# A change to a kernel

A Trainium2 kernel in Tile for eight cores. Each change is traced through the code before it is run; then its result is given, and at the end why.

## The inputs

From the reference program:

~~~python
D_MODEL = 1024
BATCH = 1
SEQ = 2048
DEPTH = 1
GRID_W = 64
CTX_LEN = 256
SSD_HEAD_DIM = 64
D_SSD = D_MODEL
SSD_HEADS = D_SSD // SSD_HEAD_DIM
D_STATE = 128
D_CONV = 5
CHUNK = 128
D_POOL = D_MODEL
POOL_WINDOWS = (2, 4, 8, 16)
N_POOL_GROUPS = len(POOL_WINDOWS)
POOL_GROUP_DIM = D_POOL // N_POOL_GROUPS
D_MIX = D_SSD + D_POOL
D_XBC = D_SSD + 2 * D_STATE
D_IN_PROJ = D_SSD + D_XBC + 2 * SSD_HEADS + D_POOL
D_FF = ((8 * D_MODEL // 3 + 255) // 256) * 256
DEEPNORM_ALPHA = (2 * DEPTH) ** 0.25
DEEPNORM_BETA = (8 * DEPTH) ** -0.25
LN_EPS = 1e-5
kernel_name = 'hybrid_ssd_pool_deepnorm_dit_block'
_first_inputs = setup_float32
_narrow_inputs = setup_float32
~~~

The reference program's inputs, by name, type and shape, before any split over the cores:

~~~text
x: bfloat16 [1, 2048, 1024]
c: bfloat16 [1, 1024]
ctx: bfloat16 [1, 256, 1024]
c_ctx: bfloat16 [1024]
emb_ln_g: bfloat16 [1024]
emb_ln_b: bfloat16 [1024]
w_ada: bfloat16 [1, 1024, 6144]
b_ada: bfloat16 [1, 6144]
in_proj: bfloat16 [1, 1024, 3360]
conv_w: bfloat16 [1, 5, 1280]
conv_b: bfloat16 [1, 1280]
dt_bias: bfloat16 [1, 2, 16]
a_log: bfloat16 [1, 2, 16]
d_skip: bfloat16 [1, 16]
ssd_norm_g: bfloat16 [1, 1024]
pool_w: bfloat16 [1, 4, 256, 256]
pool_scale: bfloat16 [1, 1024]
w_out: bfloat16 [1, 2048, 1024]
ln1_g: bfloat16 [1, 1024]
ln1_b: bfloat16 [1, 1024]
w_gate: bfloat16 [1, 1024, 2816]
w_up: bfloat16 [1, 1024, 2816]
w_down: bfloat16 [1, 2816, 1024]
ln2_g: bfloat16 [1, 1024]
ln2_b: bfloat16 [1, 1024]
~~~

## The kernel

This version passes the check below.

~~~python
import contextlib
import numpy as np
import ml_dtypes
import concourse.bass as bass
import concourse.tile as tile
from concourse import mybir
from concourse.kernels.custom_comms.mesh import tile_mesh_allgather_device, tile_mesh_alltoall_device
BF = mybir.dt.bfloat16
F32 = mybir.dt.float32
ACT = mybir.ActivationFunctionType
ALU = mybir.AluOpType
G8 = [list(range(8))]
ALPHA = 2.0 ** 0.25
EPS = 1e-5
AX = ("core_a", "core_b", "hbm")
ENG = mybir.EngineType
def input_shard_spec():
    return {
        "w_ada": (None, None, AX),
        "b_ada": (None, AX),
    }
def _consts():
    k = np.arange(128)[:, None]
    j = np.arange(128)[None, :]
    ident = (k == j)
    cb = np.concatenate([ident, k <= j, k >= j, k > j, k < j, np.ones((128, 128))], axis=1)
    cb = cb.astype(ml_dtypes.bfloat16)
    rows, cols = 32, 64
    ftab = np.zeros((8, 128, 32 + 64 + 4 + 16), np.float32)
    band = np.zeros((8, 128, 9, 128), np.float32)
    for r in range(8):
        h = (2, 4, 8, 16)[r // 2] // 2
        nr = np.minimum(np.arange(rows) + h, rows) - np.maximum(np.arange(rows) - h, 0)
        nq = np.minimum(np.arange(cols) + h, cols) - np.maximum(np.arange(cols) - h, 0)
        ftab[r, :, 0:32] = 1.0 / nr
        ftab[r, :, 32:96] = 1.0 / nq
        ftab[r, :, 96:98] = 0.0 if r == 0 else 1.0
        ftab[r, :, 98:100] = 0.0 if r == 7 else 1.0
        ftab[r, :, 100:116] = -(nr[:, None] * nq[None, :]).reshape(16, 128).T
        for e in range(9):
            dr = (k // 64) - (2 * (e - 4) + j // 64)
            dc = (k % 64) - (j % 64)
            band[r, :, e, :] = (dr >= -h) & (dr < h) & (dc >= -h) & (dc < h)
    band = band.reshape(8, 128, 1152).astype(ml_dtypes.bfloat16)
    return cb, ftab, band
class Sub:
    def __init__(self, pool, name, lo, hi, bufs=1):
        self.pool, self.name, self.off, self.hi, self.bufs, self.at = pool, name, lo, hi, bufs, {}
    def tile(self, shape, dt, name, tag=None):
        key = tag or name
        if key not in self.at:
            n = 4 if dt == F32 else 2
            for d in shape[1:]:
                n *= d
            self.at[key] = self.off
            self.off += self.bufs * ((n + 31) // 32 * 32)
            assert self.off <= self.hi, (self.name, name, self.off, self.hi)
        return self.pool.tile(shape, dt, name=name, tag=self.name + "_" + key, bufs=self.bufs, offset=self.at[key])
def kernel(tc, ins, outs):
    with tc.block(schedule_with_timeline_sim=True):
        _body(tc, ins, outs)
def _body(tc, ins, outs):
    nc = tc.nc
    out = outs[0]
    V, S, P, T, D = nc.vector, nc.scalar, nc.gpsimd, nc.tensor, nc.sync
    cb_np, ftab_np, band_np = _consts()
    cb_d = nc.inline_tensor(cb_np, "k_cb")
    ft_d = nc.inline_tensor(ftab_np, "k_ft")
    bd_d = nc.inline_tensor(band_np, "k_bd")
    pid = D.partition_id()
    pidv = V.partition_id()
    def gate(later, earlier):
        tc.add_manual_dep(later.ins, earlier.ins.name,
                          mybir.DependencyInfo(mybir.DependencyClass.Sync, mybir.DependencyReason.DATA), reason="order")
    def nosync(later, earlier):
        tc.add_manual_dep(later.ins, earlier.ins.name,
                          mybir.DependencyInfo(mybir.DependencyClass.NoSync, mybir.DependencyReason.DATA), reason="order")
    st = contextlib.ExitStack()
    with st:
        ar = st.enter_context(tc.sbuf_pool(name="ar", bufs=1))
        ps = st.enter_context(tc.psum_pool(name="ps", bufs=8))
        K = 1024
        O_WG = 23 * K
        O_S1 = O_WG + 8 * K
        O_S1R = O_S1 + 42 * K
        O_L1 = O_S1R + K
        O_L1R = O_L1 + 60 * K
        O_PL = O_L1R + 8 * K
        O_IG = O_PL + 22 * K + 512
        TOP = O_IG + 43 * K
        per = Sub(ar, "per", 0, O_WG)
        wgp = Sub(ar, "wgp", O_WG, O_S1)
        s1p = Sub(ar, "s1", O_S1, O_S1R)
        s1r = Sub(ar, "s1r", O_S1R, O_L1, 2)
        e1p = Sub(ar, "e1", O_L1, O_PL)
        l1p = Sub(ar, "l1", O_L1, O_L1R)
        l1r = Sub(ar, "l1r", O_L1R, O_PL, 2)
        plp = Sub(ar, "pl", O_PL, O_IG)
        l1x = Sub(ar, "l1x", O_L1, O_L1 + 9 * K)
        igp = Sub(ar, "ig", O_IG, TOP)
        wop = Sub(ar, "wop", TOP - 32 * K, TOP)
        s2a = Sub(ar, "s2a", O_PL, TOP - 32 * K - 5 * K)
        s2b = Sub(ar, "s2b", TOP - 32 * K - 5 * K, TOP - 32 * K, 2)
        wg2 = Sub(ar, "wg2", O_S1 + 44 * K, O_S1 + 76 * K, 4)
        s2r = Sub(ar, "s2r", O_S1 + 76 * K, O_S1 + 82 * K, 2)
        s2q = Sub(ar, "s2q", O_S1 + 82 * K, O_PL)
        s2p = Sub(ar, "s2", O_S1, O_S1 + 44 * K)
        def psum(dt=F32, tag="pt"):
            n = 512 if dt == F32 else 1024
            return ps.tile([128, n], dt, name=tag, tag=tag, bufs=2 if tag == "fl" else 3)
        rows1 = e1p.tile([128, 128], BF, name="rows1")
        rows2 = e1p.tile([128, 128], BF, name="rows2")
        cb = per.tile([128, 768], BF, name="cb")
        xt = e1p.tile([128, 2, 1024], BF, name="xt")
        D.dma_start(out=rows1[0:8, :], in_=ins["c"][0, :].rearrange("(k p) -> k p", p=128))
        S.dma_start(out=rows1[8:16, :], in_=ins["c_ctx"][:].rearrange("(k p) -> k p", p=128))
        S.dma_start(out=rows1[32:38, :], in_=ins["b_ada"][0].rearrange("(k p) -> k p", p=128))
        S.dma_start(out=rows1[16:24, :], in_=ins["emb_ln_g"][:].rearrange("(k p) -> k p", p=128))
        S.dma_start(out=rows1[24:32, :], in_=ins["emb_ln_b"][:].rearrange("(k p) -> k p", p=128))
        D.dma_start(out=cb[:], in_=cb_d[:, :])
        wada = e1p.tile([128, 8, 768], BF, name="wada")
        wv = ins["w_ada"][0].rearrange("(k p) n -> p k n", p=128)
        xv = ins["x"][0, bass.ds(pid * 256, 256), :].rearrange("(t p) d -> p t d", p=128)
        D.dma_start(out=wada[:, :, 0:384], in_=wv[:, :, 0:384])
        D.dma_start(out=xt[:, 0, :], in_=xv[:, 0, :])
        D.dma_start(out=wada[:, :, 384:768], in_=wv[:, :, 384:768])
        D.dma_start(out=xt[:, 1, :], in_=xv[:, 1, :])
        xh = e1p.tile([4, 1024], BF, name="xh")
        D.dma_start(out=xh[0:2, :], in_=ins["x"][0, bass.ds((pid * 256 + 2046) % 2048, 2), :])
        D.dma_start(out=xh[2:4, :], in_=ins["x"][0, bass.ds((pid * 256 + 256) % 2048, 2), :])
        ipv = ins["in_proj"][0].rearrange("(k p) n -> p k n", p=128)
        NW = 3 * 128 + 256 + 32
        wr = e1p.tile([128, 8, NW], BF, name="wr")
        cx = e1p.tile([128, 2, 1024], BF, name="cx")
        D.dma_start(out=wr[:, :, 384:672], in_=ipv[:, :, 2048:2336])
        P.dma_start(out=rows2[0:8, :], in_=ins["ln1_g"][0].rearrange("(k p) -> k p", p=128))
        P.dma_start(out=rows2[8:16, :], in_=ins["ln1_b"][0].rearrange("(k p) -> k p", p=128))
        P.dma_start(out=rows2[16:24, :], in_=ins["ssd_norm_g"][0].rearrange("(k p) -> k p", p=128))
        P.dma_start(out=rows2[24:32, :], in_=ins["pool_scale"][0].rearrange("(k p) -> k p", p=128))
        cwv = ins["conv_w"][0]
        P.dma_start(out=rows2[32:42, :], in_=cwv[:, 1024:1280].rearrange("k (b p) -> k b p", p=128))
        P.dma_start(out=rows2[42:44, :], in_=ins["conv_b"][0, 1024:1280].rearrange("(b p) -> b p", p=128))
        D.dma_start(out=rows2[44:49, :], in_=cwv[:, bass.ds(pid * 128, 128)])
        D.dma_start(out=rows2[49:50, :], in_=ins["conv_b"][0:1, bass.ds(pid * 128, 128)])
        ftab = s1p.tile([128, 116], F32, name="ftab")
        D.dma_start(out=ftab[:], in_=ft_d[bass.ds(pid, 1), :, :].rearrange("o p f -> p (o f)"))
        dtb = s1p.tile([128, 32], BF, name="dtb")
        P.dma_start(out=dtb[:], in_=ins["dt_bias"][:, :, :].rearrange("o d h -> o (d h)").to_broadcast([128, 32]))
        D.dma_start(out=cx[:], in_=ins["ctx"][0].rearrange("(t p) d -> p t d", p=128))
        alog = s1p.tile([128, 2, 2], BF, name="alog")
        dsk = s1p.tile([128, 1], BF, name="dsk")
        late = []
        late.append(D.dma_start(out=wr[:, :, 0:128], in_=ipv[:, :, bass.ds(pid * 128 + 1024, 128)]))
        late.append(D.dma_start(out=wr[:, :, 256:384], in_=ipv[:, :, bass.ds(pid * 128 + 2336, 128)]))
        late.append(D.dma_start(out=wr[:, :, 128:256], in_=ipv[:, :, bass.ds(pid * 128, 128)]))
        for d_ in range(2):
            late.append(D.dma_start(out=alog[:, d_, :], in_=ins["a_log"][0, d_:d_ + 1, bass.ds(pid * 2, 2)].to_broadcast([128, 2])))
        for h in range(2):
            late.append(D.dma_start(out=dsk[64 * h:64 * h + 64, :], in_=ins["d_skip"][0:1, bass.ds(pid * 2 + h, 1)].to_broadcast([64, 1])))
        ident = cb[:, 0:128]
        Uin = cb[:, 128:256]
        Lin = cb[:, 256:384]
        Mgt = cb[:, 384:512]
        Mlt = cb[:, 512:640]
        ones = cb[:, 640:768]
        eps2 = per.tile([128, 2], F32, name="eps2")
        V.memset(eps2[:, 0:1], EPS)
        V.memset(eps2[:, 1:2], -0.5)
        pt = psum(BF)
        T.transpose(pt[:, 0:38], rows1[0:38, :], ident[0:38, 0:38])
        colv = per.tile([128, 88], F32, name="colv")
        V.tensor_copy(colv[:, 0:38], pt[:, 0:38])
        embg, embb = colv[:, 16:24], colv[:, 24:32]
        sig = e1p.tile([128, 16], F32, name="sig")
        S.activation(sig[:], colv[:, 0:16], ACT.Exp, scale=-1.0)
        V.tensor_scalar(out=sig[:], in0=sig[:], scalar1=1.0, scalar2=None, op0=ALU.add)
        V.reciprocal(sig[:], sig[:])
        silc = e1p.tile([128, 2, 8], BF, name="silc")
        V.tensor_tensor(silc[:].rearrange("p a b -> p (a b)"), colv[:, 0:16], sig[:], op=ALU.mult)
        pt = psum()
        for b in range(6):
            for k in range(8):
                T.matmul(pt[:, 2 * b:2 * b + 2], wada[:, k, b * 128:(b + 1) * 128], silc[:, :, k], start=(k == 0), stop=(k == 7))
        modo = e1p.tile([128, 6, 2], F32, name="modo")
        mo_i = V.tensor_tensor(modo[:], pt[:, 0:12].rearrange("p (a b) -> p a b", b=2),
                               colv[:, 32:38].unsqueeze(2).broadcast_to([128, 6, 2]), op=ALU.add)
        mods = per.tile([128, 8, 12], F32, name="mods")
        tile_mesh_allgather_device(tc, mods[:], modo[:].rearrange("p a b -> p (a b)"), "R p f -> S p R f", replica_groups=G8, stream="m")
        def rstd(dst, var, np_):
            V.tensor_scalar(out=dst, in0=var, scalar1=EPS, scalar2=None, op0=ALU.add)
            P.tensor_tensor(dst, dst, eps2[0:np_, 1:2], op=ALU.pow)
        def ln_stats(x_ap, np_, mv, pool, nm):
            stt = pool.tile([128, 2, 6], F32, name="st_" + nm, tag="lnst")
            V.bn_stats(stt[0:np_, 0, :], x_ap[:, 0:512])
            V.bn_stats(stt[0:np_, 1, :], x_ap[:, 512:1024])
            V.bn_aggr(mv[0:np_, 0:2], stt[0:np_, :, :])
            rstd(mv[0:np_, 2:3], mv[0:np_, 1:2], np_)
        ownh = e1p.tile([128, 8, 4], BF, name="ownh")
        ownc = e1p.tile([128, 2, 8, 128], BF, name="ownc")
        xn = e1p.tile([128, 2, 1024], BF, name="xn")
        xg = igp.tile([128, 2, 8, 8, 128], BF, name="xg")
        for t in range(2):
            mv = s1r.tile([128, 3], F32, name="mv")
            ln_stats(xt[:, t, :], 128, mv, s1r, f"x{t}")
            V.tensor_scalar(out=xn[:, t, :], in0=xt[:, t, :], scalar1=mv[:, 0:1], scalar2=mv[:, 2:3], op0=ALU.subtract, op1=ALU.mult)
            pt = psum(BF)
            for k in range(8):
                T.transpose(pt[:, k * 128:(k + 1) * 128], xn[:, t, k * 128:(k + 1) * 128], ident)
            pv = pt[:].rearrange("p (k t) -> p k t", k=8)
            S.copy(ownc[:, t, 0:4, :], pv[:, 0:4, :])
            own_i = V.tensor_copy(ownc[:, t, 4:8, :], pv[:, 4:8, :])
        for t in range(2):
            tile_mesh_allgather_device(tc, xg[:, t].rearrange("p r k t -> p r (k t)"), ownc[:, t].rearrange("p k t -> p (k t)"), "R p f -> S p R f", replica_groups=G8, stream=f"x{t}")
        for n_, i in enumerate(late):
            gate(i, mo_i if n_ == 0 else own_i)
        m6 = mods[:].rearrange("p r (b c) -> p (r b) c", c=2)
        def mod(j, c):
            return m6[:, 8 * j:8 * j + 8, c]
        pt = psum(BF)
        T.transpose(pt[:, 0:50], rows2[0:50, :], ident[0:50, 0:50])
        V.tensor_copy(colv[:, 38:88], pt[:, 0:50])
        dg = s1p.tile([128, 3, 5, 128], BF, name="dg")
        for k in range(5):
            V.tensor_scalar(out=dg[:, 0, k, :], in0=ident, scalar1=colv[:, 70 + 2 * k:71 + 2 * k], scalar2=None, op0=ALU.mult)
            V.tensor_scalar(out=dg[:, 1, k, :], in0=ident, scalar1=colv[:, 71 + 2 * k:72 + 2 * k], scalar2=None, op0=ALU.mult)
            S.activation(dg[:, 2, k, :], ident, ACT.Copy, scale=colv[:, 82 + k:83 + k])
        mv = s1r.tile([128, 3], F32, name="mv")
        ln_stats(xh[:], 4, mv, s1r, "xh")
        xhn = e1p.tile([4, 1024], BF, name="xhn")
        V.tensor_scalar(out=xhn[:], in0=xh[:], scalar1=mv[0:4, 0:1], scalar2=mv[0:4, 2:3], op0=ALU.subtract, op1=ALU.mult)
        pt = psum(BF, "fl")
        for k in range(8):
            T.transpose(pt[:, k * 4:k * 4 + 4], xhn[:, k * 128:(k + 1) * 128], ident[0:4, 0:4])
        pv = pt[:, 0:32].rearrange("p (k t) -> p k t", k=8)
        V.tensor_copy(ownh[:], pv)
        def modvec(c, nm):
            g = per.tile([128, 8], F32, name="mg" + nm)
            s = per.tile([128, 8], F32, name="ms" + nm)
            V.scalar_tensor_tensor(out=g[:], in0=mod(1, c), scalar=1.0, in1=embg, op0=ALU.add, op1=ALU.mult)
            V.scalar_tensor_tensor(out=s[:], in0=mod(1, c), scalar=1.0, in1=embb, op0=ALU.add, op1=ALU.mult)
            V.tensor_tensor(s[:], s[:], mod(0, c), op=ALU.add)
            return g, s
        gx, sx = modvec(0, "x")
        sxb = e1p.tile([128, 8], BF, name="sxb")
        V.tensor_copy(sxb[:], sx[:])
        wp = igp.tile([128, 8, NW], BF, name="wp")
        for k in range(8):
            V.tensor_scalar(out=wp[:, k, 384:672], in0=wr[:, k, 384:672], scalar1=gx[:, k:k + 1], scalar2=None, op0=ALU.mult)
        bcol = s1p.tile([128, 5], F32, name="bcol")
        def colbias(i, c0, after=None):
            pt = psum(F32, "fl")
            cs = []
            for k in range(8):
                m_i = T.matmul(pt[:, 0:1], wr[:, k, c0:c0 + 128], sxb[:, k:k + 1], start=(k == 0), stop=(k == 7))
                if after is not None:
                    nosync(m_i, after)
                cs.append(m_i)
            V.tensor_copy(bcol[:, i:i + 1], pt[:, 0:1])
            return cs
        colbias(2, 384)
        colbias(3, 512)
        pt = psum()
        for k in range(8):
            T.matmul(pt[0:1, 0:32], sxb[:, k:k + 1], wr[:, k, 640:672], start=(k == 0), stop=(k == 7))
        brow = s1p.tile([1, 32], BF, name="brow")
        V.tensor_copy(brow[:], pt[0:1, 0:32])
        NS = 8 * 128 + 128
        sndt = s1p.tile([128, NS // 2], F32, name="sndt")
        snd = sndt[:].bitcast(BF)
        pre = e1p.tile([128, 2, 260], BF, name="pre")
        emask = ftab[:, 96:100]
        BCt = e1p.tile([128, 2, 256], BF, name="BCt")
        for b in range(2):
            pt = psum(F32, "stp")
            for k in range(8):
                T.matmul(pt[:, 0:256].rearrange("p (a b) -> p a b", a=2), wp[:, k, 384 + 128 * b:512 + 128 * b], ownc[:, :, k, :], start=(k == 0), stop=(k == 7))
            for k in range(8):
                T.matmul(pt[:, 256:260], wp[:, k, 384 + 128 * b:512 + 128 * b], ownh[:, k, :], start=(k == 0), stop=(k == 7))
            S.activation(pre[:, b, 2:258], pt[:, 0:256], ACT.Identity, bias=bcol[:, 2 + b:3 + b])
            V.tensor_scalar(out=pre[:, b, 0:2], in0=pt[:, 256:258], scalar1=bcol[:, 2 + b:3 + b], scalar2=emask[:, 0:1], op0=ALU.add, op1=ALU.mult)
            V.tensor_scalar(out=pre[:, b, 258:260], in0=pt[:, 258:260], scalar1=bcol[:, 2 + b:3 + b], scalar2=emask[:, 2:3], op0=ALU.add, op1=ALU.mult)
        pt = psum()
        for t in range(2):
            for k in range(8):
                T.matmul(pt[:, t * 32:t * 32 + 32], ownc[:, t, k, :], wp[:, k, 640:672], start=(k == 0), stop=False)
            T.matmul(pt[:, t * 32:t * 32 + 32], ones[0:1, :], brow[:, :], start=False, stop=True)
        V.tensor_tensor(sndt[:, 512:576].rearrange("p (a b) -> p a b", a=2), pt[:, 0:64].rearrange("p (a b) -> p a b", a=2),
                        dtb[:].unsqueeze(1).broadcast_to([128, 2, 32]), op=ALU.add)
        for b in range(2):
            pt = psum(F32, "stp")
            for k in range(5):
                T.matmul(pt[:, 0:256], dg[:, b, k, :], pre[:, b, k:k + 256], start=(k == 0), stop=(k == 4))
            S.activation(BCt[:, b, :], pt[:, 0:256], ACT.Silu, bias=colv[:, 80 + b:81 + b])
        V.tensor_copy(snd[:, 0:256], BCt[:, 1, :])
        pt = psum(BF)
        for t in range(2):
            T.transpose(pt[:, t * 128:(t + 1) * 128], BCt[:, 0, t * 128:(t + 1) * 128], ident)
        S.copy(snd[:, 256:512], pt[:, 0:256])
        pt = psum(F32, "stp")
        for t in range(2):
            T.matmul(pt[:, t * 128:(t + 1) * 128], BCt[:, 0, t * 128:(t + 1) * 128], BCt[:, 1, t * 128:(t + 1) * 128], start=True, stop=True)
        sv = snd[:, 512:1024].rearrange("p (c d f) -> p c d f", c=2, d=2)
        for d_ in range(2):
            V.tensor_tensor(sv[:, :, d_, :], pt[:, 0:256].rearrange("p (c f) -> p c f", c=2), (Uin, Lin)[d_].unsqueeze(1).broadcast_to([128, 2, 128]), op=ALU.mult)
        rcvt = s1p.tile([128, 8, NS // 2], F32, name="rcvt")
        rcv = rcvt[:].rearrange("p r f -> p (r f)").bitcast(BF).rearrange("p (r f) -> p r f", r=8)
        tile_mesh_allgather_device(tc, rcvt[:], sndt[:], "R p f -> S p R f", replica_groups=G8, stream="r")
        gc, sc_ = modvec(1, "c")
        cxT = e1p.tile([128, 8, 256], BF, name="cxT")
        for t in range(2):
            mv = s1r.tile([128, 3], F32, name="mv")
            ln_stats(cx[:, t, :], 128, mv, s1r, f"c{t}")
            cx_i = V.tensor_scalar(out=cx[:, t, :], in0=cx[:, t, :], scalar1=mv[:, 0:1], scalar2=mv[:, 2:3], op0=ALU.subtract, op1=ALU.mult)
        for kh in range(2):
            pt = psum(BF, "fl")
            for kk in range(4):
                for t in range(2):
                    T.transpose(pt[:, kk * 256 + t * 128:kk * 256 + t * 128 + 128], cx[:, t, (4 * kh + kk) * 128:(4 * kh + kk + 1) * 128], ident)
            for kk in range(4):
                k = 4 * kh + kk
                S.activation(cxT[:, k, :], pt[:, kk * 256:kk * 256 + 256], ACT.Identity, scale=gc[:, k:k + 1], bias=sc_[:, k:k + 1])
        def wscale(n_, c0):
            for k in range(8):
                V.tensor_scalar(out=wp[:, k, c0:c0 + 128], in0=wr[:, k, c0:c0 + 128], scalar1=gx[:, k:k + 1], scalar2=None, op0=ALU.mult)
            colbias(n_, c0)
        def proj_group(c0, fin, t, g, after=None, tag="fl"):
            pt = psum(F32, tag)
            for k in range(8):
                mm = T.matmul(pt[:].rearrange("p (a b) -> p a b", a=4), wp[:, k, c0:c0 + 128], xg[:, t, 4 * g:4 * g + 4, k, :], start=(k == 0), stop=(k == 7))
                if after is not None:
                    nosync(mm, after)
            return fin(t, g, pt[:].rearrange("p (a b) -> p a b", a=4)), mm
        def proj(c0, fin, after=None, tag="fl"):
            for t in range(2):
                for g in range(2):
                    r_ = proj_group(c0, fin, t, g, after, tag)
            return r_
        wscale(0, 0)
        xsp = s1p.tile([128, 2052], BF, name="xsp")
        P.memset(xsp[:, 0:2], 0.0)
        P.memset(xsp[:, 2050:2052], 0.0)
        xspv = xsp[:, 2:2050].rearrange("p (r t i) -> p t r i", t=2, i=128)
        xs_i, u_m = proj(0, lambda t, g, pv: S.activation(xspv[:, t, 4 * g:4 * g + 4, :], pv, ACT.Identity, bias=bcol[:, 0:1]), tag="stp")
        pt = psum()
        for t in range(2):
            for k in range(8):
                nosync(T.matmul(pt[:, t * 32:t * 32 + 32], cxT[:, k, 128 * t:128 + 128 * t], wr[:, k, 640:672], start=(k == 0), stop=(k == 7)), u_m)
        dtc = s1p.tile([128, 2, 2, 16], F32, name="dtc")
        V.tensor_tensor(dtc[:].rearrange("p a d h -> p a (d h)"), pt[:, 0:64].rearrange("p (a b) -> p a b", a=2), dtb[:].unsqueeze(1).broadcast_to([128, 2, 32]), op=ALU.add)
        xst = s1p.tile([128, 18, 128], BF, name="xst")
        cpre = e1p.tile([128, 2, 260], BF, name="cpre")
        P.memset(cpre[:, :, 0:2], 0.0)
        P.memset(cpre[:, :, 258:260], 0.0)
        ctB = e1p.tile([128, 256], BF, name="ctB")
        for b, (c0, dgi) in enumerate(((0, 2), (384, 0))):
            pt = psum(F32, "fl")
            for k in range(8):
                nosync(T.matmul(pt[:, 0:256], wr[:, k, c0:c0 + 128], cxT[:, k, :], start=(k == 0), stop=(k == 7)), u_m)
            S.copy(cpre[:, b, 2:258], pt[:, 0:256])
            pt = psum(F32, "fl")
            for k in range(5):
                T.matmul(pt[:, 0:256], dg[:, dgi, k, :], cpre[:, b, k:k + 256], start=(k == 0), stop=(k == 4))
            if b == 0:
                S.activation(xst[:, 0:2, :].rearrange("p a b -> p (a b)"), pt[:, 0:256], ACT.Silu, bias=colv[:, 87:88])
            else:
                cb_i = S.activation(ctB[:], pt[:, 0:256], ACT.Silu, bias=colv[:, 80:81])
        cBt = s1p.tile([128, 2, 128], BF, name="cBt")
        pt = psum(BF)
        for t in range(2):
            T.transpose(pt[:, t * 128:(t + 1) * 128], ctB[:, t * 128:(t + 1) * 128], ident)
        S.copy(cBt[:], pt[:, 0:256].rearrange("p (a b) -> p a b", a=2))
        for k in range(8):
            V.tensor_scalar(out=wp[:, k, 256:384], in0=wr[:, k, 256:384], scalar1=gx[:, k:k + 1], scalar2=None, op0=ALU.mult)
        colbias(4, 256)
        wscale(1, 128)
        egb = e1p.tile([128, 2, 1024], BF, name="egb")
        for i, n in enumerate(("emb_ln_g", "emb_ln_b")):
            gate(P.dma_start(out=egb[:, i, :], in_=ins[n][:].unsqueeze(0).to_broadcast([128, 1024])), mo_i)
        nosync(V.tensor_scalar(out=egb[:], in0=egb[:], scalar1=ALPHA, scalar2=None, op0=ALU.mult), cx_i)
        res = per.tile([128, 2, 1024], BF, name="res")
        for t in range(2):
            nosync(V.tensor_tensor(res[:, t, :], xn[:, t, :], egb[:, 0, :], op=ALU.mult), cx_i)
            V.tensor_tensor(res[:, t, :], res[:, t, :], egb[:, 1, :], op=ALU.add)
        cbf = s1p.tile([128, 3, 128], F32, name="cbf")
        P.tensor_copy(cbf[:], cb[:, 384:768].rearrange("p (a b) -> p a b", a=3))
        xsv = xst[:, 2:18, :].rearrange("p (t r) i -> p r t i", t=2)
        for g in range(4):
            pt = psum(F32, "stp")
            for k in range(5):
                T.matmul(pt[:], dg[:, 2, k, :], xsp[:, 512 * g + k:512 * g + k + 512], start=(k == 0), stop=(k == 4))
            cb_i = S.activation(xsv[:, 2 * g:2 * g + 2], pt[:].rearrange("p (r t i) -> p r t i", r=2, t=2), ACT.Silu, bias=colv[:, 87:88])
        xw = l1p.tile([128, 2, 18, 128], BF, name="xw")
        dtr = l1p.tile([128, 2, 18, 2], F32, name="dtr")
        rdt = rcvt[:, :, 512:576].rearrange("p r (c d h) -> p r c d h", c=2, d=2)
        for d_ in range(2):
            V.tensor_copy(dtr[:, d_, 0:2, :], dtc[:, :, d_, bass.ds(pidv * 2, 2)])
            for c in range(2):
                V.tensor_copy(dtr[:, d_, 2 + 8 * c:10 + 8 * c, :], rdt[:, :, c, d_, bass.ds(pidv * 2, 2)])
        ld_i = S.preload_act_table_set("natural_log_exp_and_others")
        nosync(ld_i, cb_i)
        f4 = lambda ap: ap.rearrange("p b c d -> p (b c d)")
        dt = l1p.tile([128, 2, 18, 2], F32, name="dt")
        sp1 = l1p.tile([128, 72], F32, name="sp1")
        sp2 = l1p.tile([128, 72], F32, name="sp2")
        V.tensor_scalar(out=sp1[:], in0=f4(dtr[:]), scalar1=0.0, scalar2=None, op0=ALU.max)
        V.scalar_tensor_tensor(out=sp2[:], in0=sp1[:], scalar=-2.0, in1=f4(dtr[:]), op0=ALU.mult, op1=ALU.add)
        ex_i = S.activation(sp2[:], sp2[:], ACT.Exp)
        nosync(ex_i, ld_i)
        S.activation(sp2[:], sp2[:], ACT.Ln, bias=1.0)
        V.tensor_tensor(f4(dt[:]), sp1[:], sp2[:], op=ALU.add)
        aneg = l1p.tile([128, 2, 2], F32, name="aneg")
        nosync(S.activation(aneg[:], alog[:], ACT.Exp), ld_i)
        al = l1p.tile([128, 2, 18, 2], F32, name="al")
        alb = l1p.tile([128, 2, 18, 2], BF, name="alb")
        for d_ in range(2):
            V.scalar_tensor_tensor(out=al[:, d_, :, :], in0=dt[:, d_, :, :], scalar=-1.0, in1=aneg[:, d_, :].unsqueeze(1).broadcast_to([128, 18, 2]), op0=ALU.mult, op1=ALU.mult)
        alb_i = V.tensor_copy(alb[:], al[:])
        pt = psum()
        af = al[:, 0, :, :].rearrange("p a b -> p (a b)")
        ab = al[:, 1, :, :].rearrange("p a b -> p (a b)")
        gtf, ltf, onf = (cbf[:, i, :] for i in range(3))
        T.matmul(pt[:, 0:36], gtf, af, start=True, stop=True)
        T.matmul(pt[:, 36:72], ltf, ab, start=True, stop=True)
        T.matmul(pt[:, 72:108], onf, af, start=True, stop=True)
        T.matmul(pt[:, 108:144], onf, ab, start=True, stop=True)
        ex = l1p.tile([128, 2, 2, 18, 2], F32, name="ex")
        S.activation(ex[:].rearrange("p a b c d -> p (a b c d)"), pt[:, 0:144], ACT.Exp)
        wnb = l1p.tile([128, 2, 18, 2], BF, name="wnb")
        V.tensor_tensor(f4(wnb[:]), ex[:, 0].rearrange("p b c d -> p (b c d)"), f4(dt[:]), op=ALU.mult)
        xtk = l1p.tile([128, 18, 128], BF, name="xtk")
        assert l1p.at['xw'] == O_L1
        for sl in ((0, 1, 2, 10, 3, 11), (4, 12, 5, 13, 6, 14), (7, 15, 8, 16, 9, 17)):
            pt = psum(BF)
            for q in range(6):
                T.transpose(pt[:, q * 128:(q + 1) * 128], xst[:, sl[q], :], ident)
            pv = pt[:, 0:768].rearrange("p (a b) -> p a b", b=128)
            if sl[0] == 0:
                S.copy(xtk[:, 0:2, :], pv[:, 0:2])
                S.copy(xtk[:, 2:18, :].rearrange("p (t r) i -> p r t i", t=2)[:, 0:2], pv[:, 2:6].rearrange("p (r t) i -> p r t i", t=2))
            else:
                S.copy(xtk[:, 2:18, :].rearrange("p (t r) i -> p r t i", t=2)[:, sl[0] - 2:sl[0] + 1], pv.rearrange("p (r t) i -> p r t i", t=2))
        def weigh(d_, c0, n):
            V.tensor_tensor(xw[:, d_, c0:c0 + n, :].rearrange("p c (h f) -> p (c h) f", f=64),
                            xtk[:, c0:c0 + n, :].rearrange("p c (h f) -> p (c h) f", f=64),
                            wnb[:, d_, c0:c0 + n, :].rearrange("p c h -> p (c h)").unsqueeze(2).broadcast_to([128, 2 * n, 64]), op=ALU.mult)
        for d_, c0, n in ((0, 0, 2), (1, 0, 2), (0, 2, 4), (0, 10, 4), (1, 6, 4), (1, 14, 4), (0, 6, 4), (0, 14, 4), (1, 2, 4), (1, 10, 4)):
            weigh(d_, c0, n)
        hb = l1p.tile([128, 2, 17, 128], BF, name="hb")
        def btok(slot):
            if slot < 2:
                return cBt[:, slot, :]
            t, r = (slot - 2) // 8, (slot - 2) % 8
            return rcv[:, r, 256 + 128 * t:384 + 128 * t]
        xslot = [2 + 8 * (c % 2) + c // 2 for c in range(16)]
        orders = [[0, 1] + xslot, [1, 0] + xslot[::-1]]
        for i in range(17):
            if i % 2 == 0:
                stp = psum(F32, "stp")[:].rearrange("p (a b) -> p a b", a=2)
                for i2 in range(i, min(i + 2, 17)):
                    for d_ in range(2):
                        sl = orders[d_][i2]
                        T.matmul(stp[:, i2 % 2, d_ * 128:(d_ + 1) * 128], btok(sl), xw[:, d_, sl, :], start=True, stop=True)
            pt = stp[:, i % 2, :]
            if i == 0:
                S.copy(hb[:, :, 0, :], pt[:, 0:256].rearrange("p (d f) -> p d f", d=2))
                continue
            for d_ in range(2):
                sl = orders[d_][i]
                for h in range(2):
                    V.scalar_tensor_tensor(out=hb[:, d_, i, h * 64:h * 64 + 64], in0=hb[:, d_, i - 1, h * 64:h * 64 + 64],
                                           scalar=ex[:, 1, d_, sl, h:h + 1],
                                           in1=pt[:, d_ * 128 + h * 64:d_ * 128 + h * 64 + 64], op0=ALU.mult, op1=ALU.add)
        band = plp.tile([128, 1152], BF, name="band")
        gate(D.dma_start(out=band[:], in_=bd_d[bass.ds(pid, 1), :, :].rearrange("o p f -> p (o f)")), u_m)
        norm = plp.tile([128, 2048], BF, name="norm")
        nosync(P.tensor_tensor(norm[:].rearrange("p (r c) -> p r c", c=64), ftab[:, 0:32].unsqueeze(2).broadcast_to([128, 32, 64]),
                               ftab[:, 32:96].unsqueeze(1).broadcast_to([128, 32, 64]), op=ALU.mult), cx_i)
        cnt = plp.tile([128, 16, 128], BF, name="cnt")
        nosync(P.tensor_tensor(cnt[:], ident.unsqueeze(1).broadcast_to([128, 16, 128]), ftab[:, 100:116].unsqueeze(2).broadcast_to([128, 16, 128]), op=ALU.mult), cx_i)
        utok = plp.tile([128, 16, 128], BF, name="utok")
        utv = utok[:].rearrange("p (r t) i -> p t r i", t=2)
        ub = s1p.tile([128, 2048], BF, name="ub")
        for t in range(2):
            for g in range(2):
                uch = l1r.tile([128, 4, 128], BF, name="uch")
                proj_group(256, lambda t, g, pv: S.activation(uch[:], pv, ACT.Identity, bias=bcol[:, 4:5]), t, g)
                pt = psum(BF, "fl")
                for q in range(4):
                    T.transpose(pt[:, q * 128:q * 128 + 128], uch[:, q, :], ident)
                S.copy(utv[:, t, 4 * g:4 * g + 4, :], pt[:, 0:512].rearrange("p (a b) -> p a b", a=4))
        xdt = l1p.tile([128, 2, 18, 128], BF, name="xdt")
        Gm = l1p.tile([128, 2, 4, 2, 2, 2, 128], BF, name="Gm")
        CT2 = [plp.tile([128, 4, 2, 2, 2, 128], BF, name="CT0"), l1x.tile([128, 4, 2, 2, 2, 128], BF, name="CT1")]
        ygs = l1p.tile([128, 2, 8, 128], BF, name="ygs")
        yr = per.tile([128, 2, 8, 128], BF, name="yr")
        def prep(t, k, z_s):
            s0 = 2 + 8 * t + 2 * k
            am = l1r.tile([128, 2, 2, 2, 128], BF, name="am")
            for d_ in range(2):
                V.tensor_tensor(am[:, d_].rearrange("p a b f -> p (a b) f"), (Mgt, Mlt)[d_].unsqueeze(1).broadcast_to([128, 4, 128]),
                                alb[:, d_, s0:s0 + 2, :].rearrange("p c h -> p (c h)").unsqueeze(2).broadcast_to([128, 4, 128]), op=ALU.mult)
            pe = psum()
            for q in range(2):
                for h in range(2):
                    o = pe[:, q * 256 + h * 128:q * 256 + h * 128 + 128]
                    T.matmul(o, am[:, 0, q, h, :], Uin, start=True, stop=False)
                    T.matmul(o, am[:, 1, q, h, :], Lin, start=False, stop=True)
            E_ = l1r.tile([128, 2, 2, 128], BF, name="E_")
            e_i = S.activation(E_[:].rearrange("p a b c -> p (a b c)"), pe[:], ACT.Exp)
            if z_s is not None:
                nosync(e_i, z_s)
            for q in range(2):
                cm = rcv[:, 2 * k + q, 512 + 256 * t:768 + 256 * t].rearrange("p (d f) -> p d f", d=2)
                V.tensor_tensor(Gm[:, t, k, q], E_[:, q].unsqueeze(2).broadcast_to([128, 2, 2, 128]),
                                cm.unsqueeze(1).broadcast_to([128, 2, 2, 128]), op=ALU.mult)
            for q in range(2):
                pe = psum()
                for d_ in range(2):
                    for h in range(2):
                        T.matmul(pe[:, (2 * d_ + h) * 128:(2 * d_ + h) * 128 + 128], alb[:, d_, s0 + q, h:h + 1].broadcast_to([128, 128]), (Uin, Lin)[d_], start=True, stop=True)
                ct = CT2[t][:, k, q].rearrange("p d h f -> p (d h) f")
                e_i = S.activation(ct.rearrange("p a f -> p (a f)"), pe[:], ACT.Exp)
                if z_s is not None:
                    nosync(e_i, z_s)
                CT = rcv[:, 2 * k + q, 128 * t:128 * t + 128]
                (V if t else P).tensor_tensor(ct, ct, CT.unsqueeze(1).broadcast_to([128, 4, 128]), op=ALU.mult)
            return e_i
        def xdtw(d_, s0):
            P.tensor_tensor(xdt[:, d_, s0:s0 + 4, :].rearrange("p c (h f) -> p (c h) f", f=64),
                            xtk[:, s0:s0 + 4, :].rearrange("p c (h f) -> p (c h) f", f=64),
                            dt[:, d_, s0:s0 + 4, :].rearrange("p c h -> p (c h)").unsqueeze(2).broadcast_to([128, 8, 64]), op=ALU.mult)
        def prep_t(t, z_s=None):
            nonlocal_e = None
            for g in range(2):
                for d_ in range(2):
                    xdtw(d_, 2 + 8 * t + 4 * g)
                for k in (2 * g, 2 * g + 1):
                    nonlocal_e = prep(t, k, z_s)
            return nonlocal_e
        def y_t(t, e_i):
            for g in range(2):
                z_s = S.activation(zs[:, t, 4 * g:4 * g + 4, :], zs[:, t, 4 * g:4 * g + 4, :], ACT.Silu)
                nosync(z_s, e_i)
                yp = psum(F32, "stp")
                for q4 in range(4):
                    k, q = 2 * g + q4 // 2, q4 % 2
                    sl = 2 + 8 * t + 4 * g + q4
                    c = 2 * (4 * g + q4) + t
                    yo = yp[:, q4 * 128:(q4 + 1) * 128]
                    for h in range(2):
                        hs = slice(64 * h, 64 * h + 64)
                        for d_ in range(2):
                            T.matmul(yo[hs, :], xdt[:, d_, sl, hs], Gm[:, t, k, q, h, d_, :], start=(d_ == 0 and q4 == 0), stop=False, skip_group_check=True)
                    for h in range(2):
                        hs = slice(64 * h, 64 * h + 64)
                        for d_ in range(2):
                            T.matmul(yo[hs, :], hb[:, d_, (c + 1, 16 - c)[d_], hs], CT2[t][:, k, q, d_, h, :], start=False, stop=(d_ == 1), skip_group_check=True)
                yv = ygs[:, t, 4 * g:4 * g + 4, :].rearrange("p a b -> p (a b)")
                V.scalar_tensor_tensor(out=yv, in0=xst[:, 2 + 8 * t + 4 * g:6 + 8 * t + 4 * g, :].rearrange("p a b -> p (a b)"), scalar=dsk[:, 0:1], in1=yp[:], op0=ALU.mult, op1=ALU.add)
                y_i = V.tensor_tensor(yv, yv, zs[:, t, 4 * g:4 * g + 4, :].rearrange("p a b -> p (a b)"), op=ALU.mult)
            tile_mesh_alltoall_device(tc, yr[:, t], ygs[:, t], replica_groups=G8, stream=f"y{t}")
            return y_i
        prep_t(0)
        zs = l1p.tile([128, 2, 8, 128], BF, name="zs")
        z_i, _ = proj(128, lambda t, g, pv: S.activation(zs[:, t, 4 * g:4 * g + 4, :], pv, ACT.Identity, bias=bcol[:, 1:2]))
        for b in range(4):
            pt = psum(F32, "fl")
            for q in range(4):
                T.matmul(pt[:, q * 128:q * 128 + 128], utok[:, 4 * b + q, :], cnt[:, 4 * b + q, :], start=(q == 0), stop=False, skip_group_check=True)
            ins_ = list(range(max(0, 4 * b - 4), min(16, 4 * b + 8)))
            for c in ins_:
                lo, hi = max(4 * b, c - 4), min(4 * b + 3, c + 4)
                T.matmul(pt[:, (lo - 4 * b) * 128:(hi + 1 - 4 * b) * 128], utok[:, c, :], band[:, (lo - c + 4) * 128:(hi - c + 5) * 128],
                         start=False, stop=(c == ins_[-1]), skip_group_check=True)
            V.tensor_tensor(ub[:, 512 * b:512 * b + 512], pt[:], norm[:, 512 * b:512 * b + 512], op=ALU.mult)
        dr = per.tile([128, 8, 256], BF, name="dr")
        tile_mesh_alltoall_device(tc, dr[:], ub[:].rearrange("p (r i) -> p r i", r=8), replica_groups=G8, stream="d")
        e_i = prep_t(1)
        mgb = s1p.tile([128, 2, 8], BF, name="mgb")
        gr = per.tile([128, 2, 1024], BF, name="gr")
        for i, j in enumerate((2, 5)):
            V.tensor_copy(mgb[:, i, :], mod(j, 0))
            for hf in range(2):
                pt = psum(F32, "fl")
                for q in range(4):
                    T.matmul(pt[:, q * 128:(q + 1) * 128], mgb[:, i, 4 * hf + q:4 * hf + q + 1].broadcast_to([128, 128]), ident, start=True, stop=True)
                S.copy(gr[:, i, 512 * hf:512 * hf + 512], pt[:])
        wo = wop.tile([128, 16, 1024], BF, name="wo", tag="wo")
        wov = ins["w_out"][0].rearrange("(k p) n -> p k n", p=128)
        for k in (8, 10, 12, 14, 0, 2, 4, 6):
            D.dma_start(out=wo[:, k:k + 2, :], in_=wov[:, k:k + 2, :])
        pw = per.tile([128, 4, 2, 256], BF, name="pw")
        gate(D.dma_start(out=pw[:], in_=ins["pool_w"][0].rearrange("g (k p) o -> p g k o", p=128)), u_m)
        wgu = []
        gv = ins["w_gate"][0].rearrange("(k p) n -> p k n", p=128)
        uv = ins["w_up"][0].rearrange("(k p) n -> p k n", p=128)
        def load_wgu(pool, i):
            t = pool.tile([128, 2, 8, 256], BF, name="wgu", tag="wgu")
            i1 = D.dma_start(out=t[:, 0], in_=gv[:, :, 256 * i:256 * i + 256])
            i2 = D.dma_start(out=t[:, 1], in_=uv[:, :, 256 * i:256 * i + 256])
            if i == 0 or i >= 2:
                gate(i1, alb_i if i == 0 else y_i)
                gate(i2, alb_i if i == 0 else y_i)
            wgu.append(t)
        load_wgu(wgp, 0)
        load_wgu(s2a, 1)
        y_t(0, e_i)
        y_i = y_t(1, e_i)
        for i in range(2, 11):
            load_wgu((wg2, wg2, wg2, wg2, wgp, s2a)[(i - 2) % 6], i)
        rowb = s2q.tile([128, 4, 1024], BF, name="rowb")
        for i, n in enumerate(("ln1_g", "ln1_b", "ln2_g", "ln2_b")):
            gate(D.dma_start(out=rowb[:, i, :], in_=ins[n][0:1, :].to_broadcast([128, 1024])), y_i)
        wd = []
        dv = ins["w_down"][0].rearrange("(k p) n -> p k n", p=128)
        for i in range(11):
            wd.append(s2p.tile([128, 2, 1024], BF, name=f"wd{i}"))
            gate(D.dma_start(out=wd[i][:], in_=dv[:, 2 * i:2 * i + 2, :]), y_i)
        g2c = s2a.tile([128, 8], F32, name="g2c")
        s2c = s2a.tile([128, 8], F32, name="s2c")
        V.scalar_tensor_tensor(out=g2c[:], in0=mod(4, 0), scalar=1.0, in1=colv[:, 38:46], op0=ALU.add, op1=ALU.mult)
        V.scalar_tensor_tensor(out=s2c[:], in0=mod(4, 0), scalar=1.0, in1=colv[:, 46:54], op0=ALU.add, op1=ALU.mult)
        V.tensor_tensor(s2c[:], s2c[:], mod(3, 0), op=ALU.add)
        for k in range(8):
            if k % 2:
                S.activation(wo[:, k, :], wo[:, k, :], ACT.Copy, scale=colv[:, 54 + k:55 + k])
            else:
                P.tensor_scalar(out=wo[:, k, :], in0=wo[:, k, :], scalar1=colv[:, 54 + k:55 + k], scalar2=None, op0=ALU.mult)
        pT = s2a.tile([128, 8, 256], BF, name="pT")
        for g in range(4):
            pt = psum(F32, "fl")
            for o in range(2):
                for k in range(2):
                    T.matmul(pt[:, o * 256:o * 256 + 256], pw[:, g, k, o * 128:o * 128 + 128], dr[:, 2 * g + k, :], start=(k == 0), stop=(k == 1))
            for o in range(2):
                S.activation(pT[:, 2 * g + o, :], pt[:, o * 256:o * 256 + 256], ACT.Copy, scale=colv[:, 62 + 2 * g + o:63 + 2 * g + o])
        H = lambda hf: slice(hf * 512, hf * 512 + 512)
        def p_part(t):
            for hf in range(2):
                pt = psum(F32, "fl")
                for k in range(8):
                    T.matmul(pt[:], pT[:, k, t * 128:t * 128 + 128], wo[:, 8 + k, H(hf)], start=(k == 0), stop=(k == 7))
                xb = s2b.tile([128, 512], F32, name="xb")
                V.tensor_tensor(xb[:], pt[:], gr[:, 0, H(hf)], op=ALU.mult)
                V.tensor_tensor(res[:, t, H(hf)], xb[:], res[:, t, H(hf)], op=ALU.add)
        hT = s2a.tile([128, 8, 256], BF, name="hT")
        xh1 = s2a.tile([128, 2, 1024], BF, name="xh1")
        def y_part(t):
            sq = s2a.tile([128, 8, 128], BF, name="sq", tag="sq")
            V.tensor_tensor(sq[:], yr[:, t], yr[:, t], op=ALU.mult)
            pt = psum()
            for r in range(8):
                T.matmul(pt[:, 0:1], sq[:, r, :], ones[:, 0:1], start=(r == 0), stop=(r == 7))
            rsy = s2b.tile([128, 1], F32, name="rsy")
            V.tensor_scalar(out=rsy[:], in0=pt[:, 0:1], scalar1=1.0 / 1024, scalar2=EPS, op0=ALU.mult, op1=ALU.add)
            P.tensor_tensor(rsy[:], rsy[:], eps2[:, 1:2], op=ALU.pow)
            x1 = s2a.tile([128, 1024], F32, name="x1", tag="x1")
            stt = s2b.tile([128, 2, 6], F32, name="st2", tag="lnst")
            for hf in range(2):
                pt = psum()
                for k in range(8):
                    T.matmul(pt[:], yr[:, t, k, :], wo[:, k, H(hf)], start=(k == 0), stop=(k == 7))
                V.scalar_tensor_tensor(out=x1[:, H(hf)], in0=pt[:], scalar=rsy[:, 0:1], in1=gr[:, 0, H(hf)], op0=ALU.mult, op1=ALU.mult)
                V.tensor_tensor(x1[:, H(hf)], x1[:, H(hf)], res[:, t, H(hf)], op=ALU.add)
                V.bn_stats(stt[:, hf, :], x1[:, H(hf)])
            mv = s2b.tile([128, 3], F32, name="mv2")
            V.bn_aggr(mv[:, 0:2], stt[:])
            rstd(mv[:, 2:3], mv[:, 1:2], 128)
            for hf in range(2):
                V.tensor_scalar(out=xh1[:, t, H(hf)], in0=x1[:, H(hf)], scalar1=mv[:, 0:1], scalar2=mv[:, 2:3], op0=ALU.subtract, op1=ALU.mult)
        def h_part(t, after=None):
            pt = psum(BF)
            for k in range(8):
                tr_i = T.transpose(pt[:, k * 128:(k + 1) * 128], xh1[:, t, k * 128:(k + 1) * 128], ident)
                if after is not None:
                    nosync(tr_i, after)
            for k in range(8):
                o, i_ = hT[:, k, t * 128:(t + 1) * 128], pt[:, k * 128:(k + 1) * 128]
                if k % 2 == 0:
                    S.activation(o, i_, ACT.Identity, bias=s2c[:, k:k + 1], scale=g2c[:, k:k + 1])
                else:
                    hT_i = V.tensor_scalar(out=o, in0=i_, scalar1=g2c[:, k:k + 1], scalar2=s2c[:, k:k + 1], op0=ALU.mult, op1=ALU.add)
            return hT_i
        aT = s2q.tile([128, 22, 256], BF, name="aT")
        def gate_up(f, t0, n):
            pt = psum(F32, "stp")
            i, f2 = f // 2, f % 2
            for gu in range(2):
                for k in range(8):
                    g_m = T.matmul(pt[:, gu * 256:gu * 256 + n], wgu[i][:, gu, k, f2 * 128:f2 * 128 + 128], hT[:, k, t0:t0 + n], start=(k == 0), stop=(k == 7))
            sg = s2r.tile([128, 256], BF, name="sg")
            S.activation(sg[:, 0:n], pt[:, 0:n], ACT.Silu)
            V.tensor_tensor(aT[:, f, t0:t0 + n], pt[:, 256:256 + n], sg[:, 0:n], op=ALU.mult)
            return g_m
        p_part(0)
        y_part(0)
        p_part(1)
        h_part(0)
        y_part(1)
        for f in range(4):
            g_m = gate_up(f, 0, 128)
        hT_i = h_part(1, g_m)
        for f in range(4):
            gate_up(f, 128, 128)
        for f in range(4, 22):
            gate_up(f, 0, 256)
            for ff in ((f, f - 4) if f < 8 else (f,)):
                nosync(V.tensor_tensor(wd[ff // 2][:, ff % 2, :], wd[ff // 2][:, ff % 2, :], gr[:, 1, :], op=ALU.mult), hT_i)
        r2 = s2q.tile([128, 2, 1024], BF, name="r2")
        nosync(V.tensor_scalar(out=rowb[:, 0:2, :], in0=rowb[:, 0:2, :], scalar1=ALPHA, scalar2=None, op0=ALU.mult), hT_i)
        for t in range(2):
            V.tensor_tensor(r2[:, t, :], xh1[:, t, :], rowb[:, 0, :], op=ALU.mult)
            V.tensor_tensor(r2[:, t, :], r2[:, t, :], rowb[:, 1, :], op=ALU.add)
        ov = out[0].rearrange("(r t p) d -> t p r d", r=8, t=2)
        ogt = wop.tile([128, 2, 8, 1024], BF, name="ogt", tag="wo")
        for t in range(2):
            stt = s2r.tile([128, 2, 6], F32, name="st2", tag="lnst")
            pts = []
            for hf in range(2):
                pt = psum()
                T.matmul(pt[:], ident, r2[:, t, H(hf)], start=True, stop=False)
                for f in range(22):
                    T.matmul(pt[:], aT[:, f, t * 128:t * 128 + 128], wd[f // 2][:, f % 2, H(hf)], start=False, stop=(f == 21))
                V.bn_stats(stt[:, hf, :], pt[:])
                pts.append(pt)
            mv = s2r.tile([128, 4], F32, name="mv2")
            V.bn_aggr(mv[:, 0:2], stt[:])
            rstd(mv[:, 2:3], mv[:, 1:2], 128)
            V.scalar_tensor_tensor(out=mv[:, 3:4], in0=mv[:, 0:1], scalar=-1.0, in1=mv[:, 2:3], op0=ALU.mult, op1=ALU.mult)
            xo = s2r.tile([128, 1024], BF, name="xo")
            S.activation(xo[:, H(0)], pts[0][:], ACT.Identity, bias=mv[:, 3:4], scale=mv[:, 2:3])
            V.tensor_scalar(out=xo[:, H(1)], in0=pts[1][:], scalar1=mv[:, 0:1], scalar2=mv[:, 2:3], op0=ALU.subtract, op1=ALU.mult)
            for hf in (1, 0):
                V.tensor_tensor(xo[:, H(hf)], xo[:, H(hf)], rowb[:, 2, H(hf)], op=ALU.mult)
                V.tensor_tensor(xo[:, H(hf)], xo[:, H(hf)], rowb[:, 3, H(hf)], op=ALU.add)
            tile_mesh_allgather_device(tc, ogt[:, t], xo[:], "R p f -> S p R f", replica_groups=G8, stream=f"o{t}")
            D.dma_start(out=ov[t], in_=ogt[:, t])
~~~

## The check

Each version is built for the chip and then run in the instruction-level simulator with its race detector on. The run must end, and the outputs must be finite and agree with the reference within bounds. A version can fail by a data race, a semaphore race, a deadlock, NaN or inf, wrong values, a read of memory that it has not written, or a refusal by the build. The simulator fills memory that was never written with NaN and refuses most reads of bytes that still belong to an earlier tile. Tile gives a tile its slot at its first write; tiles of one tag take their slots in the order in which the code first writes them, while other ready work may be reordered; a deadlock over slots is found when the kernel is built. The race detector takes semaphore waits and drains, with what follows from them, as order. Queue order serves between TensorE's matmuls and transposes, except in the row-tile case below; on another engine it does not order a compute instruction's write after an earlier compute instruction's read, whatever the distance. It also counts as data races, when nothing orders them, two engines on one PSUM bank and 32-partition quadrant, reads included; two matmuls from different row tiles of one tiling mode into one bank and quadrant; and two Pool instructions in which different Q7 cores both read or both write the same 16 partitions, the cores being counted from each operand's start partition. A wait on an engine's compute instruction covers its earlier compute instructions. Most reads of SBUF or PSUM bytes last written under another tensor's name are refused, padding included.

## Change 1, to the kernel above

~~~diff
--- before.py
+++ after.py
@@ -4,6 +4,7 @@
 import concourse.bass as bass
 import concourse.tile as tile
 from concourse import mybir
+from concourse.libnrt import PhysicalAddress, get_dma_mask_from_physical, logical_to_physical_core_id
 from concourse.kernels.custom_comms.mesh import tile_mesh_allgather_device, tile_mesh_alltoall_device
 BF = mybir.dt.bfloat16
 F32 = mybir.dt.float32
@@ -56,10 +57,22 @@
             self.off += self.bufs * ((n + 31) // 32 * 32)
             assert self.off <= self.hi, (self.name, name, self.off, self.hi)
         return self.pool.tile(shape, dt, name=name, tag=self.name + "_" + key, bufs=self.bufs, offset=self.at[key])
+def to_rank0(tc, dst, src, stream):
+    with tc.collective(replica_groups=G8, sems=1, shared_outs=[dst], stream=stream) as cc:
+        for arm in tc.SwitchCoreId([ENG.Pool]):
+            r = arm.logical % 8
+            core = lambda j: logical_to_physical_core_id(arm.logical - r + j, arm.node_id_4)
+            pa = PhysicalAddress.from_phys(core(0), node_id=arm.node_id_4)
+            cc.remote_dma(dst[:, r], src, remote_sem=cc.sems[0], pid=pa.pnc, routing_id=pa.rid,
+                          dma_engine_mask=get_dma_mask_from_physical(int(arm) % 128, core(0)))
+            if r == 0:
+                n = sum(get_dma_mask_from_physical(core(j), core(0)).bit_count() for j in range(8))
+                cc.wait_inc(cc.sems[0], n, acquire=[dst])
 def kernel(tc, ins, outs):
-    with tc.block(schedule_with_timeline_sim=True):
-        _body(tc, ins, outs)
-def _body(tc, ins, outs):
+    blk = contextlib.ExitStack()
+    blk.enter_context(tc.block(schedule_with_timeline_sim=True))
+    _body(tc, ins, outs, blk)
+def _body(tc, ins, outs, blk):
     nc = tc.nc
     out = outs[0]
     V, S, P, T, D = nc.vector, nc.scalar, nc.gpsimd, nc.tensor, nc.sync
@@ -713,6 +726,7 @@
             V.tensor_tensor(r2[:, t, :], r2[:, t, :], rowb[:, 1, :], op=ALU.add)
         ov = out[0].rearrange("(r t p) d -> t p r d", r=8, t=2)
         ogt = wop.tile([128, 2, 8, 1024], BF, name="ogt", tag="wo")
+        P.memset(ogt[:, 1], 0.0)
         for t in range(2):
             stt = s2r.tile([128, 2, 6], F32, name="st2", tag="lnst")
             pts = []
@@ -733,5 +747,9 @@
             for hf in (1, 0):
                 V.tensor_tensor(xo[:, H(hf)], xo[:, H(hf)], rowb[:, 2, H(hf)], op=ALU.mult)
                 V.tensor_tensor(xo[:, H(hf)], xo[:, H(hf)], rowb[:, 3, H(hf)], op=ALU.add)
-            tile_mesh_allgather_device(tc, ogt[:, t], xo[:], "R p f -> S p R f", replica_groups=G8, stream=f"o{t}")
-            D.dma_start(out=ov[t], in_=ogt[:, t])
+            if t == 0:
+                tile_mesh_allgather_device(tc, ogt[:, t], xo[:], "R p f -> S p R f", replica_groups=G8, stream=f"o{t}")
+                D.dma_start(out=ov[t], in_=ogt[:, t])
+        blk.close()
+        to_rank0(tc, ogt[:, 1], xo[:], "o1")
+        D.dma_start(out=ov[1], in_=ogt[:, 1])
~~~

### Trace

1. The diff, hunk by hunk.
   - Import: adds `PhysicalAddress`, `get_dma_mask_from_physical` and `logical_to_physical_core_id`.
   - `to_rank0`: a collective on `G8` with one semaphore and a per-core switch on Pool. It issues one remote DMA into `dst[:, r]`, with a wait only where `r == 0`.
   - `kernel` / `_body`: the block is held in an `ExitStack` and passed in as `blk`.
   - `P.memset(ogt[:, 1], 0.0)`: a new first write to `ogt` (pool `wop`, tag `wo`, bufs 1), 8 x 1024 bf16 = 16384 bytes per partition.
   - Tail: t = 0 keeps its allgather and store. For t = 1, `blk.close()` is followed by `to_rank0(tc, ogt[:, 1], xo[:], "o1")` and the store to `ov[1]`.

2. Block hunk. The `sbuf_pool` and `psum_pool` are entered through `st` inside `_body`, after the block opens. `blk.close()` now runs while `st` is still open, so the pools outlive the block they were opened in.
   - Question: are `ogt` and `xo` still live when `to_rank0` runs?
   - The pools close only at the end of `with st`, after the last store. Neither tag gets a later tile: `ogt` is the last tile of tag `wo`, and the t = 1 `xo` is the last of its tag. No printed line reclaims their bytes.
   - How the builder treats a pool that outlives its block is not printed, so nothing is concluded from it. `_body` has one path, and it reaches `blk.close()` exactly once.

3. The memset and the slot of `wo`. `wo` is 16 x 1024 x 2 = 32768 bytes, and `ogt` is 2 x 8 x 1024 x 2 = 32768 bytes at the same offset.
   - The last readers of `wo` are the matmuls of `y_part(1)`, on `wo[:, k, H(hf)]` for k 0..7. `p_part(1)` reads rows 8..15 earlier.
   - Question: can the memset on Pool wait for `wo` while those matmuls wait on Pool? The matmuls read `yr` and `wo`. The scaling of `wo` on Pool is written far earlier, and the Pool `pow` on `rsy` feeds the vector engine after the matmul.
   - In code order the memset comes after `y_part(1)`, and it is the first write of `ogt`, so the slot passes once those reads end. No cycle appears.
   - The operand is SBUF and Pool may write it. Bytes of `ogt[:, 0]` are not touched by the memset, and the t = 0 allgather fills them.
   - The Pool `pow` operations of the two final `rstd` calls, written after the memset, are on `mv`, which are other bytes.

4. `to_rank0`, shapes. `dst = ogt[:, 1]` is [128, 8, 1024], so `dst[:, r]` is [128, 1024]. `src = xo[:]` is [128, 1024] bf16. They match for r = 0, 3 and 7.
   - The name `xo` after the loop holds the t = 1 tile. Its bytes are written by the scalar activation (H(0)), the vector `tensor_scalar` (H(1)), then the four vector updates. All 1024 columns are written under that name before the block closes.
   - Its slot is the second of two in `s2r`, so the t = 0 gather's source is a separate buffer.

5. Addressing. Every arm computes `core(0)` as `arm.logical - r`, the first core of its group of eight, and sends to that core. With r = 5, the write lands in `ogt[:, 1, 5, :]` of rank 0. With r = 0 it is rank 0's own slot 0. The eight slots are disjoint, so no two senders meet.

6. Semaphore count. Rank 0 waits for `n = sum(get_dma_mask_from_physical(core(j), core(0)).bit_count() for j in range(8))`. Each sender uses `get_dma_mask_from_physical(int(arm) % 128, core(0))`.
   - Question: does the wait count what the senders post? For sender j, the mask's first argument is its own physical id, provided `int(arm) % 128` equals `core(j)`. Then the terms match one for one, including rank 0's own send.
   - The Trainium skill, under DMA, says that only the full count means all data landed. Waiting for the whole sum meets that, if each engine posts one increment. The conversion inside `remote_dma` is not printed, and nothing printed contradicts the count.

7. Could a remote write reach rank 0 before rank 0's memset has finished? `shared_outs=[dst]` declares the shared destination to the collective, which is the place for the ready signal. Its body is not printed. The memset is a tracked write of the same bytes in program order before it, so a ready signal that respects the tile's history follows the memset. No printed race.

8. Rank 0's store. `cc.wait_inc(cc.sems[0], n, acquire=[dst])` precedes `D.dma_start(out=ov[1], in_=ogt[:, 1])`. The acquire names the bytes that the store reads, so rank 0 stores eight received slices. With `"(r t p) d -> t p r d"`, `ov[1]` places slot r at rows 256r + 128 .. 256r + 255, which is the right place for rank r's second tile.

9. Ranks 1 to 7, traced the same way. For r = 3 the arm sends `xo` to `core(0)`, and `if r == 0` is false, so there is no wait. Who writes rank 3's `ogt[:, 1]`?
   - Its memset writes zeros over all 8 x 1024 columns.
   - No sender targets core 3, because every `pa` is built from `core(0)`. Rank 3's own slice is not copied locally either.
   - Therefore `D.dma_start(out=ov[1], in_=ogt[:, 1])` on rank 3 stores zeros to rows 128..255, 384..511, and so on: 1024 of 2048 rows.
   - The read is of written bytes under the right name, so neither NaN nor a stale read arises. The memset exists exactly for this.

10. What these zeros mean. Before the change, the allgather `"R p f -> S p R f"` gave every rank the same `ogt[:, t]`, and every rank stored the full `out`. After it, only rank 0's `out` is complete.
    - The reference rows are layer-norm outputs scaled by `ln2_g` and shifted by `ln2_b`. They are not zero in general, so a zero row lies far outside any bound.
    - Nothing in the printed code marks `out` as taken from core 0 alone. There is a shard spec for inputs and none for outputs. The check says that the outputs must agree, without restricting them to one core.
    - If only core 0 is compared, the version holds. If each core's output is compared, seven of them are wrong in half their rows.

11. Sender completion. No printed line makes ranks 1 to 7 wait for their sends. `xo` is not rewritten afterwards, so no write meets that outstanding read. Rank 0's wait covers arrival.

12. Weighing. Slots, shapes, counts and acquire close on the printed lines. The pool that outlives its block and the internals of the collective stay unseen. The certain fact, on every schedule, is that seven of the eight cores write zeros to half of `out`. The forecast is finite but wrong values. The main doubt is whether the comparison reads core 0 only.

Verdict before the run: it gives wrong values (chance of passing: 45 in 100).

### Result

The version passed the check.

## Why change 1 passed

A near version read memory that it had not written, or went out of bounds:

~~~text
concourse.bass_interp.WorkerFailure: Worker process crashed during simulation: 2 (exit code 1), 3 (exit code 1), 4 (exit code 1), 5 (exit code 1), 6 (exit code 1), 7 (exit code 1), 8 (exit code 1)
Worker 2 raised RuntimeError: Attempt to read data for sbuf tensor ogt_2349 (id: 181) accessed memory that's potentially conflicting with
- wo_1353 (line 59, id: 109)
(The other workers' errors are in this exception's `raised`, and on stderr.)
~~~

From that version to this one:

~~~diff
--- before.py
+++ after.py
@@ -727,4 +727,5 @@
         ov = out[0].rearrange("(r t p) d -> t p r d", r=8, t=2)
         ogt = wop.tile([128, 2, 8, 1024], BF, name="ogt", tag="wo")
+        P.memset(ogt[:, 1], 0.0)
         for t in range(2):
             stt = s2r.tile([128, 2, 6], F32, name="st2", tag="lnst")
~~~

The riskiest place is the second half of `ogt` on cores other than rank 0. In `to_rank0` every arm builds its target from `core(0)`, and only the arm with `r == 0` declares an arrival, so no peer fills their `ogt[:, 1]`. Yet every core executes `D.dma_start(out=ov[1], in_=ogt[:, 1])`. The line that keeps this legal is `P.memset(ogt[:, 1], 0.0)`: it writes all 8 x 1024 columns under the name `ogt`, after the matmuls that last read `wo`.

The near version lacks only that line. Its message says that reading `ogt` touched memory still belonging to `wo`, the earlier tile of tag `wo` at the same offset; worker 2 is printed, and workers 2 to 8 crashed. Worker 1, likely rank 0, is not listed; rank 0 receives all eight slices. The message does not name the instruction, but the store of `ov[1]` is the only printed read of `ogt[:, 1]`. The deciding rule, from the check's text, is that most reads of SBUF or PSUM bytes last written under another tensor's name are refused.

On rank 0, `acquire=[dst]` makes the store wait for the full count. The other ranks store zeros in 1024 of 2048 rows. The pass indicates that those copies are not held to the reference; the comparison's code is not printed.

On a chip. No chip run of this version is shown, and a pass in the simulator leaves that open.

The trace in hindsight. Step 12 went wrong in its forecast: it took one of the two readings that step 10 had left open. Step 9 had it right: ranks 1 to 7 read written bytes, and the memset "exists exactly for this". Step 10 noted that "Nothing in the printed code marks `out` as taken from core 0 alone", and also that the version holds if only core 0 is compared. Step 12 then forecast wrong values, which assumed, unchecked, that all eight copies are compared. The change's own design pointed the other way: `to_rank0` gathers to `core(0)` alone, and the memset supplies harmless bytes for stores elsewhere. The check's words do not say which copies are compared, so that was evidence, not proof.

Steps 6 and 11 speak loosely of rank 0's wait: `wait_inc` executes nothing itself; it is the `acquire` that makes rank 0's store wait. Step 9's "so there is no wait" is not right for the store: it stands after the switch, so on every rank it waits for the largest count that any arm announced, and the join pads the other arms up to that count. That wait brings no data to ranks 1 to 7, so their zeros stay. Step 7 left the order of the memset against remote writes to the unprinted body of the collective; the pass shows no race there in the simulator.

To carry over. When a gather is narrowed to one receiving core but all cores keep the store, check that each remaining core has written the stored bytes under that tile's name, and settle which core's output counts before calling its filler values wrong.
